# A change to a kernel

A Trainium2 kernel in raw Bass. Each change is traced through the code before it is run; then its result is given, and at the end why.

## The inputs

From the reference program:

~~~python
D_MODEL = 1024
BATCH = 1
SEQ = 1024
DEPTH = 1
N_ATTN_HEADS = 8
ATTN_HEAD_DIM = 64
N_KV_GROUPS = 2
Q_LORA_RANK = 256
N_IDX_HEADS = 8
IDX_HEAD_DIM = 64
TOPK_MAX = 256
Q_BLOCK = 128
N_BUCKETS = 32
MAX_DISTANCE = 128
N_REC_HEADS = 4
REC_HEAD_DIM = 128
CHUNK = 64
FFN_HIDDEN = -(-8 * D_MODEL // (3 * 256)) * 256
ATTN_WIDTH = N_ATTN_HEADS * ATTN_HEAD_DIM
KV_WIDTH = N_KV_GROUPS * ATTN_HEAD_DIM
IDX_Q_WIDTH = N_IDX_HEADS * IDX_HEAD_DIM
REC_WIDTH = N_REC_HEADS * REC_HEAD_DIM
IN_SPLITS = [Q_LORA_RANK, KV_WIDTH, KV_WIDTH, IDX_HEAD_DIM, N_IDX_HEADS,
             REC_WIDTH, REC_WIDTH, REC_WIDTH, REC_WIDTH, 2 * D_MODEL]
IN_WIDTH = sum(IN_SPLITS)
IN_POINTS = [int(p) for p in np.cumsum(IN_SPLITS)[:-1]]
EPS = 1e-6
kernel_name = "hybrid_dsa_hgrn2_gated_block"
_drawn_inputs = setup_inputs
def setup_inputs(seed: int = 0) -> dict:
    key = jax.random.key(seed)
    ks = jax.random.split(key, 20)
    f32 = jnp.float32
    def w(k, shape, fan_in):
        return jax.random.normal(k, shape, f32) * (fan_in ** -0.5)
    def gain(k, shape):
        return 1.0 + 0.02 * jax.random.normal(k, shape, f32)
    return {
        "x": jax.random.normal(ks[0], (BATCH, SEQ, D_MODEL), f32),
        "c": jax.random.normal(ks[1], (BATCH, D_MODEL), f32),
        "w_ada": w(ks[2], (DEPTH, D_MODEL, 6 * D_MODEL), D_MODEL),
        "b_ada": 0.02 * jax.random.normal(ks[3], (DEPTH, 6 * D_MODEL), f32),
        "norm1_w": gain(ks[4], (DEPTH, D_MODEL)),
        "w_in": w(ks[5], (DEPTH, D_MODEL, IN_WIDTH), D_MODEL),
        "q_norm_w": gain(ks[6], (DEPTH, Q_LORA_RANK)),
        "w_uq": w(ks[7], (DEPTH, Q_LORA_RANK, ATTN_WIDTH), Q_LORA_RANK),
        "w_uq_idx": w(ks[8], (DEPTH, Q_LORA_RANK, IDX_Q_WIDTH), Q_LORA_RANK),
        "rel_bias": 0.5 * jax.random.normal(ks[9], (N_BUCKETS, N_ATTN_HEADS), f32),
        "lb_logits": 0.5 * jax.random.normal(ks[10], (DEPTH + 1, REC_WIDTH), f32),
        "rec_norm_w": gain(ks[11], (DEPTH, REC_HEAD_DIM)),
        "w_branch_attn": w(ks[12], (DEPTH, ATTN_WIDTH, D_MODEL), ATTN_WIDTH),
        "w_branch_rec": w(ks[13], (DEPTH, REC_WIDTH, D_MODEL), REC_WIDTH),
        "w_out": w(ks[14], (DEPTH, D_MODEL, D_MODEL), D_MODEL),
        "norm2_w": gain(ks[15], (DEPTH, D_MODEL)),
        "w_ffn_gate": w(ks[16], (DEPTH, D_MODEL, FFN_HIDDEN), D_MODEL),
        "w_ffn_up": w(ks[17], (DEPTH, D_MODEL, FFN_HIDDEN), D_MODEL),
        "w_ffn_down": w(ks[18], (DEPTH, FFN_HIDDEN, D_MODEL), FFN_HIDDEN),
        "final_norm_w": gain(ks[19], (D_MODEL,)),
    }
def setup_inputs(seed=0):
    import zlib
    import numpy as np
    out = dict(_drawn_inputs(seed))
    spreads = {}
    factors = {'norm1_w': 5.87,
     'q_norm_w': 8.0,
     'lb_logits': 5.801,
     'rec_norm_w': 8.0,
     'norm2_w': 15.811,
     'final_norm_w': 7.777,
     'rel_bias': 6.254}
    for name, (base, spread) in spreads.items():
        noise = np.random.default_rng([zlib.crc32(name.encode()), seed]).standard_normal(out[name].shape)
        drawn = base * np.exp(spread * noise) if base else spread * noise
        out[name] = __import__('jax').numpy.asarray(drawn.astype(out[name].dtype))
    for name, factor in factors.items():
        out[name] = (out[name] * factor).astype(out[name].dtype)
    return out
~~~

## The kernel

This version passes the check below. Parts that the changes do not touch are left out, as marked.

~~~python
import math
from contextlib import ExitStack
import numpy as np
import concourse.bass as bass
from concourse import mybir
F32 = mybir.dt.float32
F32R = mybir.dt.float32r
I32 = mybir.dt.int32
U8 = mybir.dt.uint8
ALU = mybir.AluOpType
ACT = mybir.ActivationFunctionType
AX = mybir.AxisListType
P = 128
SEQ = 1024
D = 1024
KD = D // P
NT = SEQ // P
HALF = 512
NH = 8
HD = 64
LORA = 256
NIH = 8
TOPK = 256
NB = 32
MAXD = 128
RH = 4
# ... lines 27 to 39 left out
        self.fills, self.last = [0] * slots, [(None, None)] * slots
# ... lines 41 to 58 left out
def build(nc, ctx, T):
# ... lines 60 to 80 left out
    hT_hi, hT_lo = rounded("hT_hi", A0, KD, SEQ), rounded("hT_lo", B0, KD, SEQ)
# ... lines 82 to 96 left out
    sgT = [at(G0 + 1024 * i, SEQ) for i in range(2)]
    rqT = [at(G0 + 2048 + 1024 * i, SEQ) for i in range(2)]
    kkT = at(G0 + 4096, SEQ)
    cumT = at(G0 + 5120, SEQ)
    expT = [at(G0 + 6144 + 1024 * i, SEQ) for i in range(2)]
    zT = [at(G0 + 8192 + 1024 * i, SEQ) for i in range(2)]
    bias_rev = at(G0 + 8192, NH, 256)
    flip = at(G0 + 10240, P)
    qaT = at(G0 + 10240, SEQ)
    gb_rows = at(G0 + 11264, 2, D)
    mask_wide = at(G0 + 11264, 8, P)
    kl_tok = at(G0 + 11264, NT, P)
    pT_rec = at(G0 + 12288, NT, P)
# ... lines 110 to 159 left out
    lvl_mask = sb("lvl_mask", [P, 8, P], U8)
    bias8 = sb("bias8", [P, NH, 256])
    early_at = [arena_base + 4 * (H0 + 2 * SEQ), nc.sbuf_base - 4 * 2 * SEQ]
    e_hi = [nc.alloc_sbuf_tensor_at(f"e_hi{i}", [P, SEQ], F32R, offset=o) for i, o in enumerate(early_at)]
    e_lo = [nc.alloc_sbuf_tensor_at(f"e_lo{i}", [P, SEQ], F32R, offset=o + 4 * SEQ) for i, o in enumerate(early_at)]
# ... lines 165 to 174 left out
    pp = [ctx.enter_context(nc.psum_tensor(f"pp{i}", [P, 1024], F32)) for i in range(4)]
    bank = [pp[i // 2][:, (i % 2) * 512:(i % 2) * 512 + 512] for i in range(8)]
# ... lines 177 to 205 left out
    pj_full = sem("pj_full")
    pj_free = sem("pj_free")
# ... lines 208 to 235 left out
    e_lo_ready = sem("e_lo_ready")
    rows_used = sem("rows_used")
    ks_full = sem("ks_full")
    ks_read = sem("ks_read")
# ... lines 240 to 243 left out
    kk_ready = sem("kk_ready")
    g_ready = sem("g_ready")
    cum_ready = sem("cum_ready")
    diff_ready = sem("diff_ready")
    exp_ready = sem("exp_ready")
    z_ready = sem("z_ready")
    kl_full = sem("kl_full")
    kl_free = sem("kl_free")
    u_full = sem("u_full")
    state_ready = sem("state_ready")
    lv_full = sem("lv_full")
    lv_free = sem("lv_free")
    ro_full = sem("ro_full")
# ... lines 257 to 316 left out
    G_UQ = G_UQI + 8
    G_RFQ = [G_UQ + 8, G_UQ + 12, G_UQ + 24, G_UQ + 36]
    G_GATE = [g + 4 for g in G_RFQ[1:]]
# ... lines 320 to 329 left out
    E = {}
    def plan_split(name, src, dst):
        s = len(ring.order) % 2
        E[name] = len(E)
# ... lines 334 to 343 left out
        plan_tile(("rf", h), C_RF + h * P)
        plan_tile(("rq", h), C_RQ + h * P)
    def plan_gates(q):
        for j in range(4):
            plan_tile(("gate", q, j), C_GATE + (4 * q + j) * P)
# ... lines 349 to 351 left out
    for name, done in (("uqi", G_UQI + 8), ("uq", G_UQ + 8)):
        slot = len(ring.order) % 2
        ring.add(name, slot, T["w_uq_idx" if name == "uqi" else "w_uq"][0].rearrange("(k p) c -> p k c", p=P), ring_uq[slot], (pj_full, done))
    plan_rf_rq(0)
    plan_rows("ri", [(C_RI, RW)])
    plan_rf_rq(1)
    plan_rows("rg", [(C_RG, RW)])
# ... lines 359 to 365 left out
    E_NAMES = list(E)
    E_GROUP = {"k0": G_B, "k1": G_B + 2, "ki": G_B + 4}
    for h in range(RH):
        E_GROUP[("rf", h)], E_GROUP[("rq", h)] = G_RFQ[h], G_RFQ[h] + 2
    for q in range(4):
        E_GROUP.update({("gate", q, j): G_GATE[q] + 2 * j for j in range(4)})
    E_USED = [(pj_full, E_GROUP[n] + 2) if n in E_GROUP else (rows_used, 4 * ("a", "ri", "rg").index(n[0]) + n[1] + 1) for n in E_NAMES]
    def split_views(name):
        e, s = E[name], ring.slot[name]
        if name[0] == "a":
            cut = lambda ap: ap.rearrange("p (k c) -> p k c", c=512)[:, :, 0:LORA + P + NIH]
            return ring_uq[s][:, :, 0:LORA + P + NIH], cut(e_hi[e % 2]), cut(e_lo[e % 2])
        return ring_buf[:, s].rearrange("p k c -> p (k c)"), e_hi[e % 2][:, :], e_lo[e % 2][:, :]
# ... lines 379 to 387 left out
    def split_hi(act, n, i=0, per=0):
# ... lines 389 to 391 left out
        act.activation(w_hi[n % 2][:, :], raw[:, n % 4, :], ACT.Copy).then_inc(hi_ready, 1)
    def split_lo(dve, n, i=0, per=0):
        dve.wait_ge(hi_ready, i * per + (n + 1))
        dve.tensor_tensor(w_lo[n % 2][:, :], raw[:, n % 4, :], w_hi[n % 2][:, :].bitcast(F32), ALU.subtract).then_inc(lo_ready, 1)
    def split_product(out, pairs, start=True, stop=True):
        for k, (ah, al, bh, bl) in enumerate(pairs):
            nc.tensor.matmul(out, ah, bh, start=start and k == 0, stop=False)
            nc.tensor.matmul(out, ah, bl, start=False, stop=False)
# ... lines 400 to 405 stand in the diff
    for b, h in ITEMS:
        PT_GROUPS.append(PT_GROUPS[-1] + (b + 4) // 4)
    @block.sync
    def _(sp):
        rows = [
            (V_C, T["c"].rearrange("o (r p) -> (o r) p", p=P), 8),
# ... lines 412 to 423 left out
        def load(name):
# ... lines 425 to 427 left out
            for to, of in zip(dst, src) if isinstance(dst, list) else [(dst, src)]:
                sp.dma_start(to, of).then_inc(ring_full[ring.slot[name]], 16)
# ... lines 430 to 439 left out
        sp.wait_ge(pj_full, G_END)
# ... lines 441 to 445 left out
        sp.wait_ge(ro_full, 2 * RH)
        sp.wait_ge(brow_stored, 16)
        sp.dma_start(bias_rev, bass.AP(bias_d.tensor, 0, [[1, P], [384, NH], [1, 256]])).then_inc(bias_loaded, 16)
        for r, c0 in enumerate((2 * D, 5 * D)):
            sp.dma_start(gb_rows[:, r, :], T["b_ada"][:, c0:c0 + D].broadcast_to([P, D])).then_inc(gb_loaded, 16)
# ... lines 451 to 499 left out
        def down_steps(th, steps, i=0):
            for f in steps:
                n = S_DN + th * KF + f
                sp.wait_ge(lo_ready, i * 4 + (n - 3))
                sp.dma_start(raw[:, n % 4, :].unsqueeze(1), wd[:, bass.ds(i * 4 + f, 1), :]).then_inc(raw_full[n % 4], 16)
# ... lines 505 to 507 left out
        for hf in range(2):
# ... lines 509 to 512 left out
        sp.dma_start(fin_row, T["final_norm_w"].rearrange("(o d) -> o d", o=1).broadcast_to([P, D])).then_inc(fin_loaded, 16)
# ... lines 514 to 523 left out
    def _(pool):
# ... lines 525 to 534 left out
        for g in range(0, 16, 2):
            k, hf = divmod(g, 2)
            cols = slice(hf * HALF, (hf + 1) * HALF)
            pool.wait_ge(hT_hi_ready, g + 1)
            pool.tensor_tensor(hT_lo[:, k, cols], h_tmp[g % 4], hT_hi[:, k, cols].bitcast(F32), ALU.subtract).then_inc(hT_lo_even, 1)
        def split_rests(a, b):
            for e in range(E[a], E[b] + 1):
                name = E_NAMES[e]
                raw_tile, hi, lo = split_views(name)
                pool.wait_ge(e_hi_ready, e + 1)
                pool.tensor_tensor(lo, raw_tile, hi.bitcast(F32), ALU.subtract).then_inc(e_lo_ready, 1)
        split_rests(("a", 0), "ki")
        for n, b in enumerate(SCORED):
            pool.wait_ge(sc_added, NIH * (n + 1))
# ... lines 549 to 590 stand in the diff
        pool.affine_select(out=flip, in_=flip, compare_op=ALU.not_equal, fill=1.0, base=1 - P,
                           pattern=[[1, P]], channel_multiplier=1).then_inc(flip_ready, 1)
        pool.wait_ge(bias_ready, 4)
        pool.wait_ge(masks01, 2)
        pool.wait_ge(topk_done, len(SCORED))
        pool.wait_ge(on_ready, 2)
# ... lines 597 to 616 left out
    def _(act):
# ... lines 618 to 622 left out
        def evac(g, out, in_, f=ACT.Copy, **kw):
            act.wait_ge(pj_full, g + 1)
            act.activation(out, in_, f, **kw).then_inc(pj_free, 1)
        hi_done = [0]
        def split_to(last):
            while hi_done[0] <= last:
# ... lines 629 to 636 left out
                act.activation(hi, raw_tile, ACT.Copy).then_inc(e_hi_ready, 1)
                hi_done[0] += 1
        def split_ahead(name):
            split_to(E[name])
            e = E[name] + 1
            if e < len(E) and ring.order.index(E_NAMES[e]) == ring.order.index(name) + 1:
                split_to(e)
        act.wait_ge(vcol_ready, 1)
        act.activation(c_act[:, :], vcol[:, V_C:V_C + KD], ACT.Silu).then_inc(cact_ready, 1)
# ... lines 646 to 655 left out
        act.activation(brow[:, :], bank[6][0:NH, 0:384], ACT.Copy).then_inc(brow_ready, 1)
        for g in range(16):
            k, hf = divmod(g, 2)
            act.wait_ge(tr_free, g + 1)
            act.activation(hT_hi[:, k, hf * HALF:(hf + 1) * HALF], h_tmp[g % 4], ACT.Copy).then_inc(hT_hi_ready, 1)
# ... lines 661 to 668 left out
        for t in range(NT):
# ... lines 670 to 676 left out
            act.activation(wi[:, t, :], ps[:, 384:392], ACT.Copy, scale=(NIH ** -0.5) * (HD ** -0.5)).then_inc(ks_read, 1)
# ... lines 678 to 684 left out
        for m in range(4):
            for hf in range(2):
                g = G_UQI + 2 * m + hf
                evac(g, qiT[:, m, hf * HALF:(hf + 1) * HALF], bank[g % 2])
# ... lines 689 to 698 left out
        def to_dram(g, f, dst, in_=None):
            n = spills[0]
            spills[0] += 1
            if n >= 2:
                act.wait_ge(spilled[n % 2], 16 * (n // 2))
            if in_ is None:
                evac(g, spill[n % 2], bank[g % 2], f)
                act.wait_ge(pj_free, g + 1)
            else:
                act.activation(spill[n % 2], in_, f).then_inc(ks_read, 1)
                act.wait_ge(ks_read, g)
            act.dma_start(dst, spill[n % 2]).then_inc(spilled[n % 2], 16)
        qD = q_d.rearrange("(m p) t -> m p t", p=P)
        for m in range(4):
            for hf in range(2):
                to_dram(G_UQ + 2 * m + hf, ACT.Copy, qD[m, :, hf * HALF:(hf + 1) * HALF])
        def rfq(h):
            for k, (dst, f) in enumerate(((sgT[h % 2], ACT.Sigmoid), (rqT[h % 2], ACT.Silu))):
                split_ahead((("rf", "rq")[k], h))
                for hf in range(2):
                    g = G_RFQ[h] + 2 * k + hf
                    evac(g, dst[:, hf * HALF:(hf + 1) * HALF], bank[g % 2], f)
        def logf(h):
            act.wait_ge(f_ready, h + 1)
            act.wait_ge(kk_ready, h + 1)
            act.activation(sgT[h % 2], sgT[h % 2], ACT.Ln).then_inc(g_ready, 1)
        def exponentials(h, u):
            n = h * UNITS + u
            if u == 0:
                if n >= 2:
                    act.wait_ge(z_ready, n - 1)
                act.activation(expT[n % 2], cumT, ACT.Exp).then_inc(exp_ready, 1)
            else:
                act.wait_ge(diff_ready, h * (UNITS - 1) + u)
                act.activation(expT[n % 2], expT[n % 2], ACT.Exp).then_inc(exp_ready, 1)
        def rec_start(h):
            act.wait_ge(cum_ready, h + 1)
            a3 = cumT.rearrange("p (c t) -> p c t", t=P)
            act.activation(decay[:, :].unsqueeze(2), a3[:, :, P - 1:P], ACT.Exp).then_inc(act_step, 1)
# ... lines 738 to 763 stand in the diff
        for t in range(NT):
            wait_rows(1, t)
            act.activation(ri_tok[:, t, :], bank[t], ACT.Copy).then_inc(ks_read, 1)
        rfq(1)
        split_to(E[("gate", 0, 0)])
        rgD = rg_d.rearrange("(t p) c -> t p c", p=P)
# ... lines 770 to 788 stand in the diff
        act.activation(rstd[:, 32:64], ss[:, 32:64], ACT.Sqrt).then_inc(std3_done, 1)
        for n in range(8):
            h, k = divmod(n, 2)
            act.wait_ge(rt_full, n + 1)
            act.activation(rec_hi[:, h, k * HALF:(k + 1) * HALF], bank[2 + n % 2], ACT.Copy,
                           scale=vcol[:, V_RN:V_RN + 1]).then_inc(rt_free, 1)
        for j in range(4):
            act.wait_ge(bias_full, j + 1)
            act.activation(bias8[:, 2 * j:2 * j + 2, :], bank[j % 2].rearrange("p (h j) -> p h j", h=2), ACT.Copy).then_inc(bias_ready, 1)
# ... lines 798 to 807 left out
        def unload(i):
# ... lines 809 to 811 left out
            for k in range((b + 4) // 4):
# ... lines 813 to 815 left out
                act.activation(pT[i % 2][:, 4 * k:4 * k + n, :], bank[6 + g % 2][:, 0:n * P].rearrange("p (c t) -> p c t", t=P),
                               ACT.Copy).then_inc(pt_free, 1)
        def attn_out(b):
            act.wait_ge(at_full, b + 1)
            act.activation(attn_hi[:, :, ORDER[b] * P:(ORDER[b] + 1) * P], bank[b % 2].rearrange("p (c t) -> p c t", t=P), ACT.Copy).then_inc(attn_hi_ready, 1)
# ... lines 821 to 830 left out
        def stationary_hi(st, src):
            hi = mix_hi if st < ST_DN else hid_hi
            act.activation(hi[st % 2][:, :], src, ACT.Copy).then_inc(st_hi, 1)
# ... lines 834 to 854 left out
        for g in range(2 * KD):
# ... lines 856 to 861 left out
            act.activation(h2_hi[:, k, hf * HALF:(hf + 1) * HALF], h2_tmp[g % 2], ACT.Copy).then_inc(h2_hi_ready, 1)
        def two_hidden(i):
            for j in range(2):
                for hf in range(2):
# ... lines 866 to 871 left out
                    act.activation(silu_buf[2 * j + hf], bank[4 * j + hf], ACT.Silu).then_inc(silu_ready, 1)
# ... lines 873 to 904 left out
    def _(pe):
        def use(name):
            pe.wait_ge(ring_full[ring.slot[name]], ring.full[name])
        def product(out, pairs):
            for k, (a, b) in enumerate(pairs):
                last = pe.matmul(out, a, b, start=(k == 0), stop=(k == len(pairs) - 1))
            return last
        def turn4(dst, tiles):
            for c, a in enumerate(tiles):
                last = pe.transpose(dst[:, c * P:(c + 1) * P], a, ident[:, :])
# ... lines 915 to 921 left out
        def ada_chunk(j, out):
            for q in range(4):
                use(("ada", j, q))
                for k in range(2):
                    last = pe.matmul(out, c_wide[:, 2 * q + k, :], ring_uq[ring.slot[("ada", j, q)]][:, k, :], start=(q + k == 0), stop=(q == 3 and k == 1))
                last.then_inc(ada_done, 1)
# ... lines 928 to 938 left out
        def token_major(n, name, width):
            for q in range(4):
                e = E[(name, q)]
                pe.wait_ge(e_lo_ready, e + 1)
                hi, lo = (w[e % 2].rearrange("p (k c) -> p k c", c=512) for w in (e_hi, e_lo))
                for t in range(NT):
                    cols = slice(t * P, (t + 1) * P)
                    last = split_product(bank[t][:, 0:width], [(hT_hi[:, 2 * q + k, cols], hT_lo[:, 2 * q + k, cols], hi[:, k, 0:width], lo[:, k, 0:width])
                                                               for k in range(2)], q == 0, q == 3)
                    if t == NT - 1:
                        last.then_inc(rows_used, 1)
                    elif q == 3:
                        last.then_inc(ks_full, 1)
# ... lines 952 to 956 left out
        def featmajor(g0, w, rhs, kn):
            for hf in range(2):
                g = g0 + hf
                pe.wait_ge(pj_free, g - 1)
                product(bank[g % 2], [(w(k), rhs[:, k, hf * HALF:(hf + 1) * HALF]) for k in range(kn)]).then_inc(pj_full, 1)
        def one_tile(name, g0):
            e = E[name]
            pe.wait_ge(e_lo_ready, e + 1)
            for hf in range(2):
                g = g0 + hf
                if g >= 2:
                    pe.wait_ge(pj_free, g - 1)
                if g < 2:
# ... lines 970 to 977 stand in the diff
        for m, name in enumerate(("k0", "k1", "ki")):
            one_tile(name, G_B + 2 * m)
        pe.wait_ge(cqn_ready, 1)
        for n in range(4):
            g = TR_CQ + n
# ... lines 983 to 990 left out
        pe.wait_ge(pj_free, G_UQI + 8)
        for i, (b, h) in enumerate([(b, h) for b in SCORED for h in range(NIH)]):
# ... lines 993 to 995 left out
            for c0 in range(0, n, HALF):
                c1 = min(n, c0 + HALF)
                last = pe.matmul(pp[1 + i % 2][:, c0:c1], qiT[lo:lo + HD, h // 2, b * P:(b + 1) * P], kiT[lo:lo + HD, c0:c1], start=True, stop=True)
            last.then_inc(sc_full, 1)
        use("uq")
        w_q = ring_uq[ring.slot["uq"]]
        for m in range(4):
            featmajor(G_UQ + 2 * m, lambda k: w_q[:, k, m * P:(m + 1) * P], cqT, 2)
# ... lines 1004 to 1011 stand in the diff
                pe.wait_ge(sc_relu, len(SCORED) * NIH)
                pe.wait_ge(ks_read, 3 * NT)
# ... lines 1014 to 1038 stand in the diff
                    pairs = [(pT_rec[:, c, :], ri_tok[:, c, h * P:(h + 1) * P])]
                    if c:
# ... lines 1041 to 1049 stand in the diff
        token_major(1, "ri", RW)
        rfq(1)
# ... lines 1052 to 1073 stand in the diff
        pe.wait_ge(on_ready, 2)
        for n in range(2 * RH):
            h, k = divmod(n, 2)
            if n >= 2:
                pe.wait_ge(rt_lo, n - 1)
            turn4(bank[2 + n % 2], [rg_tok[:, 4 * k + c, h * P:(h + 1) * P] for c in range(4)]).then_inc(rt_full, 1)
        pe.wait_ge(rt_lo, 2 * RH)
# ... lines 1081 to 1090 left out
        def scores(i):
# ... lines 1092 to 1095 left out
            for c0 in range(0, n, HALF):
                c1 = min(n, c0 + HALF)
                last = pe.matmul(pp[1 + i % 2][:, c0:c1], qT[lo:lo + HD, h // 2, b * P:(b + 1) * P], kt[lo:lo + HD, c0:c1], start=True, stop=True)
            last.then_inc(s_full, 1)
# ... lines 1100 to 1107 left out
        def weigh(i):
            b, h = ITEMS[i]
            pe.wait_ge(pt_free, PT_GROUPS[i + 1])
            turn_of = i // NH
            if h == 0 and turn_of >= 2:
                pe.wait_ge(attn_lo_ready, turn_of - 1)
            product(bank[turn_of % 2][:, h * HD:(h + 1) * HD],
                    [(pT[i % 2][:, c, :], v_tok[:, c, (h // 4) * HD:(h // 4 + 1) * HD]) for c in range(b + 1)]).then_inc(pv_full, 1)
# ... lines 1116 to 1118 left out
        for i in range(len(ITEMS) + 2):
# ... lines 1120 to 1123 left out
            if i >= 2:
                weigh(i - 2)
# ... lines 1126 to 1129 left out
        for m in range(KD):
# ... lines 1131 to 1133 left out
            for r, (hi, lo) in enumerate(((attn_hi, attn_lo), (rec_hi, rec_lo))):
                for hf in range(2):
                    cols = slice(hf * HALF, (hf + 1) * HALF)
                    w = [slice((4 * r + k) * P, (4 * r + k + 1) * P) for k in range(4)]
                    last = split_product(bank[4 * (m % 2) + 2 * r + hf],
                                         [(w_hi[m % 2][:, w[k]], w_lo[m % 2][:, w[k]], hi[:, k, cols], lo[:, k, cols]) for k in range(4)])
                last.then_inc(w_used if r else y_full, 1)
        def rows(n, ah, al, full, start=False, stop=False, gated=None):
            for t in range(4):
# ... lines 1143 to 1145 left out
                for dh in range(2):
                    cols = slice(dh * HALF, (dh + 1) * HALF)
                    last = split_product(bank[2 * t + dh], [(ah[:, a], al[:, a], w_hi[n % 2][:, cols], w_lo[n % 2][:, cols])], start, stop)
                if t == 3:
                    last.then_inc(w_used, 1)
                elif stop:
                    last.then_inc(full, 1)
# ... lines 1153 to 1165 left out
        def hidden(j, m, hf, i=0):
# ... lines 1167 to 1171 left out
            last = split_product(bank[4 * j + 2 * m + hf],
# ... lines 1173 to 1204 left out
    def _(dve):
# ... lines 1206 to 1216 left out
        dve.tensor_copy(c_wide[:, :, :], c_act[:, :].unsqueeze(2).broadcast_to([P, KD, P])).then_inc(cwide_ready, 1)
# ... lines 1218 to 1220 left out
        dve.tensor_scalar(ss[:, 8:16], ss[:, 0:8], 1.0 / D, EPS, ALU.mult, ALU.add).then_inc(ssum1, 1)
# ... lines 1222 to 1225 left out
        dve.tensor_tensor(lb_e[:, RH:2 * RH], lb1, lb[:, :], ALU.subtract).then_inc(lb_ready, 1)
        dve.wait_ge(std1_done, 1)
        link(dve.reciprocal(rstd[:, 8:16], rstd[:, 0:8]))
        for t in range(NT):
            dve.tensor_scalar(x_tok[:, t, :], x_tok[:, t, :], rstd[:, 8 + t:9 + t], None, ALU.mult).then_inc(xn_ready, 1)
# ... lines 1231 to 1234 left out
        dve.tensor_scalar(one_lb[:, :], lb[:, :], -1.0, 1.0, ALU.mult, ALU.add).then_inc(lb_ready, 1)
# ... lines 1236 to 1250 left out
        def rest_odd(g):
            k, hf = divmod(g, 2)
            cols = slice(hf * HALF, (hf + 1) * HALF)
            dve.wait_ge(hT_hi_ready, g + 1)
            dve.tensor_tensor(hT_lo[:, k, cols], h_tmp[g % 4], hT_hi[:, k, cols].bitcast(F32), ALU.subtract).then_inc(hT_lo_odd, 1)
        for g in range(16):
# ... lines 1257 to 1263 left out
            dve.tensor_scalar(h_tmp[g % 4], bank[2 + g % 4], gain1[:, k:k + 1], mod[:, k:k + 1], ALU.mult, ALU.add).then_inc(tr_free, 1)
# ... lines 1265 to 1267 left out
        dve.wait_ge(ks_read, NT)
        dve.tensor_scalar(ss[:, 24:32], ss[:, 16:24], 1.0 / LORA, EPS, ALU.mult, ALU.add).then_inc(ssum2, 1)
        dve.wait_ge(std2_done, 1)
        link(dve.reciprocal(rstd[:, 24:32], rstd[:, 16:24]))
        dve.tensor_tensor(cq_tok, cq_tok, rstd[:, 24:32].unsqueeze(2).broadcast_to([P, NT, LORA]), ALU.mult).then_inc(cqn_ready, 1)
        for n in range(4):
# ... lines 1274 to 1276 left out
            dve.tensor_scalar(cqT[:, kk, hf * HALF:(hf + 1) * HALF], bank[2 + g % 4], vcol[:, V_QN + kk:V_QN + kk + 1], None,
                              ALU.mult).then_inc(tr_free, 1)
        topk_steps = [0, 0, 0]
        i = 0
        for b in SCORED:
            n = P * (b + 1)
            for h in range(NIH):
                dve.wait_ge(sc_relu, i + 1)
                if h == 0:
                    ins = dve.tensor_scalar(W[b], relu_buf[i % 2][:, 0:n], wi[:, b, h:h + 1], None, ALU.mult)
                else:
                    dve.wait_ge(sc_added, i)
                    ins = dve.scalar_tensor_tensor(W[b], relu_buf[i % 2][:, 0:n], wi[:, b, h:h + 1], W[b], ALU.mult, ALU.add)
                ins.then_inc(sc_added, 1)
                i += 1
        def topk(blocks, first=0, last=TOPK // 8):
            for b in blocks:
                dve.wait_ge(sc_masked, b - SCORED[0] + 1)
            for r in range(first, last):
                for j, b in enumerate(blocks):
                    if topk_steps[j]:
                        dve.wait_ge(topk_step, topk_steps[j])
                    dve.max(top8[:, 8 * j:8 * j + 8], W[b]).then_inc(topk_step, 1)
                    topk_steps[2] += 1
                    topk_steps[j] = topk_steps[2]
                for j, b in enumerate(blocks):
                    dve.wait_ge(topk_step, topk_steps[j])
                    dve.match_replace(out=W[b], in_to_replace=top8[:, 8 * j:8 * j + 8], in_values=W[b], imm_value=PICKED).then_inc(topk_step, 1)
                    topk_steps[2] += 1
                    topk_steps[j] = topk_steps[2]
            if last < TOPK // 8:
                return
            for j, b in enumerate(blocks):
                dve.wait_ge(topk_step, topk_steps[j])
                dve.tensor_scalar(W[b], W[b], (PICKED + NONCAUSAL) / 2, MASKED, ALU.is_gt, ALU.mult).then_inc(topk_done, 1)
        def cumulate(h):
            dve.wait_ge(g_ready, h + 1)
# ... lines 1314 to 1357 stand in the diff
                add = bank[4 + c // 4][:, (c % 4) * P:(c % 4 + 1) * P]
                if c == 0:
                    link(dve.tensor_copy(states[:, 1, :], add))
                else:
                    ins = dve.scalar_tensor_tensor(states[:, c + 1, :], states[:, c, :], decay[:, c:c + 1], add, ALU.mult, ALU.add)
                    if c < NT - 2:
# ... lines 1364 to 1387 stand in the diff
        dve.wait_ge(std3_done, 1)
        link(dve.reciprocal(rstd[:, 32:64], rstd[:, 32:64]))
        o3 = at(F0, NT * RH, P)
        dve.tensor_tensor(o3, o3, rstd[:, 32:64].unsqueeze(2).broadcast_to([P, NT * RH, P]), ALU.mult).then_inc(on_ready, 1)
        dve.wait_ge(on_ready, 1)
        dve.wait_ge(rg_loaded, 16)
        dve.tensor_tensor(rg_tok, ri_tok, rg_tok, ALU.mult).then_inc(on_ready, 1)
# ... lines 1395 to 1401 left out
        for n in range(2 * RH):
            h, k = divmod(n, 2)
            cols = slice(k * HALF, (k + 1) * HALF)
            dve.wait_ge(rt_free, n + 1)
            dve.scalar_tensor_tensor(rec_lo[:, h, cols], bank[2 + n % 2], vcol[:, V_RN:V_RN + 1], rec_hi[:, h, cols].bitcast(F32),
                                     ALU.mult, ALU.subtract).then_inc(rt_lo, 1)
        link(dve.tensor_tensor(mod[:, 16:32], mod[:, 16:32], vcol[:, V_BADA + 24:V_BADA + 40], ALU.add))
        link(dve.tensor_scalar(gain2[:, :], mod[:, 24:32], 1.0, None, ALU.add))
        link(dve.tensor_tensor(gain2[:, :], gain2[:, :], vcol[:, V_N2:V_N2 + KD], ALU.mult))
# ... lines 1411 to 1427 left out
        def attn_norm(b):
# ... lines 1429 to 1432 left out
            dve.tensor_tensor(attn_tok.rearrange("p (h c) -> p h c", c=HD), bank[b % 2].rearrange("p (h c) -> p h c", c=HD),
                              rinv[:, :].unsqueeze(2).broadcast_to([P, NH, HD]), ALU.mult).then_inc(o_read, 1)
        def attn_rest(b):
            dve.wait_ge(attn_hi_ready, b + 1)
            cols = slice(ORDER[b] * P, (ORDER[b] + 1) * P)
            dve.tensor_tensor(attn_lo[:, :, cols], bank[b % 2].rearrange("p (c t) -> p c t", t=P), attn_hi[:, :, cols].bitcast(F32),
                              ALU.subtract).then_inc(attn_lo_ready, 1)
# ... lines 1440 to 1460 left out
        def stationary_lo(st, src, i=0):
            hi, lo = (mix_hi, mix_lo) if st < ST_DN else (hid_hi, hid_lo)
            dve.wait_ge(st_hi, i * 4 + (st + 1))
            dve.tensor_tensor(lo[st % 2][:, :], src, hi[st % 2][:, :].bitcast(F32), ALU.subtract).then_inc(st_lo, 1)
        def gate_rows(t, full, last_step, tmp, gate, gated, added):
# ... lines 1466 to 1471 left out
            dve.tensor_tensor(tmp[t % 2], pp[t % 4][:, :], gate, ALU.mult).then_inc(gated, 1)
        def gate_res(t):
            gate_rows(t, res_full, S_WO + KD * (t // 4 + 1), res_tmp, g1_row, res_gated, x1_ready)
        def norm2(hf):
            dve.wait_ge(sq4_done, 4 * hf + 4)
            dve.tensor_scalar(ss[:, 8 + 4 * hf:12 + 4 * hf], ss[:, 4 * hf:4 * hf + 4], 1.0 / D, EPS, ALU.mult, ALU.add).then_inc(ssum4, 1)
# ... lines 1478 to 1481 left out
            for t in range(4 * hf, 4 * hf + 4):
                dve.tensor_scalar(xn2[t], x1[:, t, :], rstd[:, 8 + t:9 + t], None, ALU.mult).then_inc(xn2_ready, 1)
# ... lines 1484 to 1506 left out
        def h2_rest(g):
            hf, k = divmod(g, KD)
            cols = slice(hf * HALF, (hf + 1) * HALF)
            dve.wait_ge(h2_hi_ready, g + 1)
            dve.tensor_tensor(h2_lo[:, k, cols], h2_tmp[g % 2], h2_hi[:, k, cols].bitcast(F32), ALU.subtract).then_inc(h2_ready, 1)
        for hf in range(2):
# ... lines 1513 to 1599 left out
~~~

## The check

Each version is built for the chip and then run in the instruction-level simulator with its race detector on. The run must end, and the outputs must be finite and agree with the reference within bounds. A version can fail by a data race, a semaphore race, a deadlock, NaN or inf, wrong values, a read of memory that it has not written, or a refusal by the build. The simulator fills memory that was never written with NaN and refuses most reads of bytes that still belong to an earlier tile. The race detector takes semaphore waits and drains, with what follows from them, as order. Queue order serves between TensorE's matmuls and transposes, except in the row-tile case below; on another engine it does not order a compute instruction's write after an earlier compute instruction's read, whatever the distance. It also counts as data races, when nothing orders them, two engines on one PSUM bank and 32-partition quadrant, reads included; two matmuls from different row tiles of one tiling mode into one bank and quadrant; and two Pool instructions in which different Q7 cores both read or both write the same 16 partitions, the cores being counted from each operand's start partition. A wait on an engine's compute instruction covers its earlier compute instructions. Most reads of SBUF or PSUM bytes last written under another tensor's name are refused, padding included.

## Change 1, to the kernel above

~~~diff
--- before.py
+++ after.py
@@ -400,6 +400,16 @@
             last = nc.tensor.matmul(out, al, bh, start=False, stop=stop and k == len(pairs) - 1)
         return last
     UNITS = 9
+    LV = 9
+    REC_TILES = [("gate", 0, j) for j in range(4)] + [("rf", 2), ("rq", 2)] + [("gate", 1, j) for j in range(4)] + [("rf", 3), ("rq", 3)]
+    REC_TILES += [("gate", q, j) for q in (2, 3) for j in range(4)]
+    REC_FIRST = [0, 12, 22, 32]
+    REC_PRE = [4, 2, 2, 2]
+    def half_after(h, i):
+        x = REC_FIRST[h] + REC_PRE[h] + i
+        return [x] if x < (REC_FIRST + [2 * len(REC_TILES)])[h + 1] else []
+    def halves_before(h):
+        return range(REC_FIRST[h], REC_FIRST[h] + REC_PRE[h])
     ORDER = list(reversed(range(NT)))
     ITEMS = [(b, h) for b in ORDER for h in range(NH)]
     PT_GROUPS = [0]
@@ -549,42 +559,56 @@
             diag = W[b][:, b * P:(b + 1) * P]
             pool.affine_select(out=diag, in_=diag, compare_op=ALU.is_ge, fill=NONCAUSAL, base=0,
                                pattern=[[-1, P]], channel_multiplier=1).then_inc(sc_masked, 1)
-        for h in range(RH):
-            if h == 0:
-                split_rests(("rf", 0), ("rq", 0))
+        def forget(h):
             pool.wait_ge(lb_ready, 1)
             pool.wait_ge(pj_free, G_RFQ[h] + 2)
             pool.tensor_scalar(sgT[h % 2], sgT[h % 2], one_lb[:, h:h + 1], lb[:, h:h + 1], ALU.mult, ALU.add).then_inc(f_ready, 1)
+        def keep(h):
             pool.wait_ge(f_ready, h + 1)
             if h:
                 pool.wait_ge(ro_full, 2 * h)
             pool.tensor_scalar(kkT, sgT[h % 2], -1.0, 1.0, ALU.mult, ALU.add).then_inc(kk_ready, 1)
-            if h == 0:
-                split_rests(("ri", 0), ("gate", 0, 3))
-            if h == 1:
-                split_rests(("rf", 2), ("gate", 1, 3))
-            if h == 2:
-                split_rests(("rf", 3), ("gate", 2, 3))
-            if h == 3:
-                split_rests(("gate", 3, 0), ("gate", 3, 3))
-            pool.wait_ge(cum_ready, h + 1)
+        def rest_of_next(x):
+            if x % 2 == 0 and x // 2 + 1 < len(REC_TILES):
+                split_rests(REC_TILES[x // 2 + 1], REC_TILES[x // 2 + 1])
+        def differences(h, u):
             a3 = cumT.rearrange("p (c t) -> p c t", t=P)
-            for u in range(1, UNITS):
-                n = h * UNITS + u
-                if n >= 2:
-                    pool.wait_ge(z_ready, n - 1)
-                e = expT[n % 2]
-                if u == 1:
-                    pool.tensor_tensor(e.rearrange("p (c t) -> p c t", t=P), a3[:, :, P - 1:P].broadcast_to([P, NT, P]), a3,
-                                       ALU.subtract).then_inc(diff_ready, 1)
-                    continue
-                m = P >> (u - 1)
-                a4 = cumT.rearrange("p (b two m) -> p b two m", two=2, m=m)
-                e4 = e.rearrange("p (b two m) -> p b two m", two=2, m=m)
-                nb = SEQ // (2 * m)
-                ref = a4[:, :, 0, m - 1:m].broadcast_to([P, nb, m])
-                pool.tensor_tensor(e4[:, :, 0, :], ref, a4[:, :, 0, :], ALU.subtract)
-                pool.tensor_tensor(e4[:, :, 1, :], a4[:, :, 1, :], ref, ALU.subtract).then_inc(diff_ready, 1)
+            n = h * UNITS + u
+            if n >= 2:
+                pool.wait_ge(z_ready, n - 1)
+            e = expT[n % 2]
+            if u == 1:
+                pool.wait_ge(cum_ready, h + 1)
+                pool.tensor_tensor(e.rearrange("p (c t) -> p c t", t=P), a3[:, :, P - 1:P].broadcast_to([P, NT, P]), a3,
+                                   ALU.subtract).then_inc(diff_ready, 1)
+                return
+            m = P >> (u - 1)
+            a4 = cumT.rearrange("p (b two m) -> p b two m", two=2, m=m)
+            e4 = e.rearrange("p (b two m) -> p b two m", two=2, m=m)
+            nb = SEQ // (2 * m)
+            ref = a4[:, :, 0, m - 1:m].broadcast_to([P, nb, m])
+            pool.tensor_tensor(e4[:, :, 0, :], ref, a4[:, :, 0, :], ALU.subtract)
+            pool.tensor_tensor(e4[:, :, 1, :], a4[:, :, 1, :], ref, ALU.subtract).then_inc(diff_ready, 1)
+        split_rests(("rf", 0), ("rq", 0))
+        forget(0)
+        keep(0)
+        split_rests(("ri", 0), ("rg", 1))
+        forget(1)
+        split_rests(("rg", 2), ("gate", 0, 0))
+        for h in range(RH):
+            if h:
+                keep(h)
+                if h + 1 < RH:
+                    forget(h + 1)
+            for x in halves_before(h):
+                rest_of_next(x)
+            differences(h, 1)
+            differences(h, 2)
+            for i in range(UNITS):
+                if i + 3 < UNITS:
+                    differences(h, i + 3)
+                for x in half_after(h, i):
+                    rest_of_next(x)
         pool.wait_ge(ro_full, 2 * RH)
         pool.memset(flip, 0.0).then_inc(pool_step, 1)
         pool.wait_ge(pool_step, 3)
@@ -738,26 +762,30 @@
             steps[0] += 1
             exponentials(h, 0)
             exponentials(h, 1)
-        def rec(h):
-            for u in range(2, UNITS):
-                exponentials(h, u)
-                if u == 2:
-                    for k in range(2):
-                        act.wait_ge(kl_full, 2 * h + k + 1)
-                        act.activation(kl_tok[:, 4 * k:4 * k + 4, :], bank[2 + k].rearrange("p (c t) -> p c t", t=P),
-                                       ACT.Copy).then_inc(kl_free, 1)
+        def last_keys(h):
+            for k in range(2):
+                act.wait_ge(kl_full, 2 * h + k + 1)
+                act.activation(kl_tok[:, 4 * k:4 * k + 4, :], bank[2 + k].rearrange("p (c t) -> p c t", t=P),
+                               ACT.Copy).then_inc(kl_free, 1)
+        def rec_out(h):
             for k in range(2):
                 act.wait_ge(ro_full, 2 * h + k + 1)
                 act.activation(ri_tok[:, 4 * k:4 * k + 4, h * P:(h + 1) * P], bank[2 + k].rearrange("p (c t) -> p c t", t=P),
                                ACT.Copy).then_inc(ro_free, 1)
         gT = gates_d.rearrange("(m p) t -> m p t", p=P)
-        def gates(q):
-            for j in range(8):
-                if j == 6:
-                    rec_start(q)
-                if j % 2 == 0:
-                    split_ahead(("gate", q, j // 2))
-                to_dram(G_GATE[q] + j, ACT.Sigmoid, gT[4 * q + j // 2, :, (j % 2) * HALF:(j % 2 + 1) * HALF])
+        def half(x):
+            name, hf = REC_TILES[x // 2], x % 2
+            cols = slice(hf * HALF, (hf + 1) * HALF)
+            g = G_GATE[0] + x
+            if hf == 0:
+                split_ahead(name)
+            if name[0] == "gate":
+                to_dram(g, ACT.Sigmoid, gT[4 * name[1] + name[2], :, cols])
+            elif name[0] == "rf":
+                evac(g, sgT[name[1] % 2][:, cols], bank[g % 2], ACT.Sigmoid)
+            else:
+                act.wait_ge(z_ready, (name[1] - 1) * UNITS)
+                evac(g, rqT[name[1] % 2][:, cols], bank[g % 2], ACT.Silu)
         rfq(0)
         logf(0)
         split_to(E[("rf", 1)])
@@ -770,19 +798,22 @@
         for t in range(NT):
             wait_rows(2, t)
             to_dram(2 * NT + t + 1, ACT.Silu, rgD[t], bank[t])
-        gates(0)
-        rec(0)
-        logf(1)
-        rfq(2)
-        gates(1)
-        rec(1)
-        logf(2)
-        rfq(3)
-        gates(2)
-        rec(2)
-        logf(3)
-        gates(3)
-        rec(3)
+        for h in range(RH):
+            if h:
+                logf(h)
+            for x in halves_before(h):
+                half(x)
+                if x == REC_FIRST[h]:
+                    rec_start(h)
+            exponentials(h, 2)
+            for i in range(UNITS):
+                if i == 0:
+                    last_keys(h)
+                if i + 3 < UNITS:
+                    exponentials(h, i + 3)
+                for x in half_after(h, i):
+                    half(x)
+            rec_out(h)
         act.wait_ge(ro_free, 2 * RH)
         act.activation(o_sq, ri_tok.rearrange("p t c -> p (t c)"), ACT.Square).then_inc(osq_ready, 1)
         act.wait_ge(ssum3, 1)
@@ -970,8 +1001,6 @@
                     pe.wait_ge(ks_read, g + 1)
                 if g - G_RFQ[1] in (0, 1):
                     pe.wait_ge(ks_read, NT + 1 + g % 2)
-                if g - G_GATE[0] in (0, 1):
-                    pe.wait_ge(ks_read, 2 * NT + 1 + g % 2)
                 cols = slice(hf * HALF, (hf + 1) * HALF)
                 split_product(bank[g % 2], [(e_hi[e % 2][:, k * P:(k + 1) * P], e_lo[e % 2][:, k * P:(k + 1) * P],
                                              hT_hi[:, k, cols], hT_lo[:, k, cols]) for k in range(KD)]).then_inc(pj_full, 1)
@@ -1004,8 +1033,38 @@
         def rfq(h):
             one_tile(("rf", h), G_RFQ[h])
             one_tile(("rq", h), G_RFQ[h] + 2)
-        def rec(h):
-            q, nz = rqT[h % 2], 8 * h
+        def half(x):
+            name, hf = REC_TILES[x // 2], x % 2
+            e, g = E[name], G_GATE[0] + x
+            cols = slice(hf * HALF, (hf + 1) * HALF)
+            if hf == 0:
+                pe.wait_ge(e_lo_ready, e + 1)
+            pe.wait_ge(pj_free, g - 1)
+            if x < 2:
+                pe.wait_ge(ks_read, 2 * NT + 1 + g % 2)
+            split_product(bank[g % 2], [(e_hi[e % 2][:, k * P:(k + 1) * P], e_lo[e % 2][:, k * P:(k + 1) * P],
+                                         hT_hi[:, k, cols], hT_lo[:, k, cols]) for k in range(KD)]).then_inc(pj_full, 1)
+        def level(h, u):
+            nz = 8 * h
+            if u == 0:
+                for k in range(2):
+                    if h:
+                        pe.wait_ge(lv_free, LV * h - 1 + k)
+                    for c in range(4 * k, 4 * k + 4):
+                        last = pe.matmul(bank[6 + k][:, (c % 4) * P:(c % 4 + 1) * P], kkT[:, c * P:(c + 1) * P], rqT[h % 2][:, c * P:(c + 1) * P],
+                                         start=True, stop=True)
+                    last.then_inc(lv_full, 1)
+                return
+            m = P >> u
+            z = zT[(nz + u) % 2]
+            later = z.rearrange("p (c b two m) -> p c b two m", c=NT, two=2, m=m)
+            pe.wait_ge(z_ready, h * UNITS + u + 2)
+            pe.wait_ge(lv_free, LV * h + max(u, 2))
+            for c in range(NT):
+                last = pe.matmul(bank[6 + u % 2][:, c * 64:(c + 1) * 64], z[:, c * P:(c + 1) * P], later[:, c, :, 1, :], start=True, stop=True)
+            last.then_inc(lv_full, 1)
+        def rec_first(h):
+            nz = 8 * h
             if h:
                 pe.wait_ge(ro_free, 2 * h)
             else:
@@ -1014,25 +1073,14 @@
             pe.wait_ge(z_ready, h * UNITS + 2)
             for k in range(2):
                 turn4(bank[2 + k], [zT[nz % 2][:, c * P:(c + 1) * P] for c in range(4 * k, 4 * k + 4)]).then_inc(kl_full, 1)
-            def level(u):
-                a, r = (kkT, q) if u == 0 else (zT[(nz + u) % 2],) * 2
-                for k in range(2):
-                    g = 16 * h + 2 * u + k
-                    if g >= 2:
-                        pe.wait_ge(lv_free, g - 1)
-                    for c in range(4 * k, 4 * k + 4):
-                        last = pe.matmul(bank[6 + k][:, (c % 4) * P:(c % 4 + 1) * P], a[:, c * P:(c + 1) * P], r[:, c * P:(c + 1) * P], start=True, stop=True)
-                    last.then_inc(lv_full, 1)
-            level(0)
+        def rec_adds(h):
             pe.wait_ge(kl_free, 2 * h + 2)
             for k in range(2):
                 for c in range(4 * k, min(4 * k + 4, NT - 1)):
                     last = pe.matmul(bank[4 + k][:, (c % 4) * P:(c % 4 + 1) * P], kl_tok[:, c, :], ri_tok[:, c, h * P:(h + 1) * P], start=True, stop=True)
                 last.then_inc(u_full, 1)
-            for u in range(1, 8):
-                pe.wait_ge(z_ready, h * UNITS + u + 2)
-                level(u)
-            pe.wait_ge(lv_free, 16 * h + 16)
+        def rec_last(h):
+            pe.wait_ge(lv_free, LV * h + LV)
             pe.wait_ge(state_ready, h + 1)
             for k in range(2):
                 for c in range(4 * k, 4 * k + 4):
@@ -1041,9 +1089,6 @@
                         pairs.append((qaT[:, c * P:(c + 1) * P], states[:, c, :]))
                     last = product(bank[2 + k][:, (c % 4) * P:(c % 4 + 1) * P], pairs)
                 last.then_inc(ro_full, 1)
-        def gates(q):
-            for j in range(4):
-                one_tile(("gate", q, j), G_GATE[q] + 2 * j)
         rfq(0)
         pe.wait_ge(pj_free, G_RFQ[1])
         pe.wait_ge(sc_relu, len(SCORED) * NIH)
@@ -1052,22 +1097,26 @@
         pe.wait_ge(pj_free, G_RFQ[1] + 4)
         pe.wait_ge(ks_read, 2 * NT)
         token_major(2, "rg", RW)
-        gates(0)
-        rec(0)
-        rfq(2)
-        gates(1)
-        rec(1)
-        rfq(3)
-        gates(2)
-        rec(2)
-        gates(3)
-        rec(3)
+        for h in range(RH):
+            for x in halves_before(h):
+                half(x)
+            for i in range(UNITS):
+                if i == 0:
+                    rec_first(h)
+                if i == 1:
+                    rec_adds(h)
+                if i < UNITS - 1:
+                    level(h, i)
+                else:
+                    rec_last(h)
+                for x in half_after(h, i):
+                    half(x)
         pe.wait_ge(pj_free, G_END)
         for j in range(4, 8):
             if j >= 6:
                 pe.wait_ge(mod_read, j - 1)
             ada_chunk(j, bank[j % 2])
-        pe.wait_ge(lv_free, 16 * RH)
+        pe.wait_ge(lv_free, LV * RH)
         for j in range(8, 12):
             ada_chunk(j, bank[j - 4])
         pe.wait_ge(ro_free, 2 * RH)
@@ -1314,44 +1363,46 @@
             if h:
                 dve.wait_ge(ro_full, 2 * h)
             dve.tensor_tensor_scan(cumT, scan_gate[:, :], sgT[h % 2], 0.0, ALU.mult, ALU.add).then_inc(cum_ready, 1)
-        def rec(h):
+        def weigh(h, u):
             q, nz = rqT[h % 2], 8 * h
-            def weigh(u):
-                n = h * UNITS + u
-                dve.wait_ge(exp_ready, n + 1)
-                e = expT[n % 2]
-                if u == 0:
-                    if h:
-                        dve.wait_ge(ro_full, 2 * h)
-                    else:
-                        dve.wait_ge(pj_free, G_RFQ[h] + 4)
-                    dve.tensor_tensor(qaT, q, e, ALU.mult).then_inc(z_ready, 1)
-                    return
-                z = zT[(nz + u - 1) % 2]
-                if u == 1:
-                    dve.wait_ge(kk_ready, h + 1)
-                    if h:
-                        dve.wait_ge(lv_full, 16 * h)
-                    dve.tensor_tensor(z, kkT, e, ALU.mult).then_inc(z_ready, 1)
-                    return
-                if u == 3:
-                    dve.wait_ge(kl_full, 2 * h + 2)
-                elif u > 3:
-                    dve.wait_ge(lv_full, 16 * h + 2 * (u - 2))
-                m = P >> (u - 1)
-                z4, e4, k4, q4 = (a.rearrange("p (b two m) -> p b two m", two=2, m=m) for a in (z, e, kkT, q))
-                dve.tensor_tensor(z4[:, :, 0, :], k4[:, :, 0, :], e4[:, :, 0, :], ALU.mult)
-                dve.tensor_tensor(z4[:, :, 1, :], q4[:, :, 1, :], e4[:, :, 1, :], ALU.mult).then_inc(z_ready, 1)
-            def place(u):
+            n = h * UNITS + u
+            dve.wait_ge(exp_ready, n + 1)
+            e = expT[n % 2]
+            if u == 0:
+                if h:
+                    dve.wait_ge(ro_full, 2 * h)
+                dve.wait_ge(pj_free, G_RFQ[h] + 4)
+                dve.tensor_tensor(qaT, q, e, ALU.mult).then_inc(z_ready, 1)
+                return
+            z = zT[(nz + u - 1) % 2]
+            if u == 1:
+                dve.wait_ge(kk_ready, h + 1)
+                if h:
+                    dve.wait_ge(lv_full, LV * h)
+                dve.tensor_tensor(z, kkT, e, ALU.mult).then_inc(z_ready, 1)
+                return
+            if u == 3:
+                dve.wait_ge(kl_full, 2 * h + 2)
+            elif u > 3:
+                dve.wait_ge(lv_full, LV * h + u - 1)
+            m = P >> (u - 1)
+            z4, e4, k4, q4 = (a.rearrange("p (b two m) -> p b two m", two=2, m=m) for a in (z, e, kkT, q))
+            dve.tensor_tensor(z4[:, :, 0, :], k4[:, :, 0, :], e4[:, :, 0, :], ALU.mult)
+            dve.tensor_tensor(z4[:, :, 1, :], q4[:, :, 1, :], e4[:, :, 1, :], ALU.mult).then_inc(z_ready, 1)
+        def place(h, u):
+            if u == 0:
                 for k in range(2):
-                    g = 16 * h + 2 * u + k
-                    dve.wait_ge(lv_full, g + 1)
-                    dve.copy_predicated(pT_rec[:, 4 * k:4 * k + 4, :], lvl_mask[:, u, :].unsqueeze(1).broadcast_to([P, 4, P]),
+                    dve.wait_ge(lv_full, LV * h + k + 1)
+                    dve.copy_predicated(pT_rec[:, 4 * k:4 * k + 4, :], lvl_mask[:, 0, :].unsqueeze(1).broadcast_to([P, 4, P]),
                                         bank[6 + k].rearrange("p (c t) -> p c t", t=P)).then_inc(lv_free, 1)
-            for u in range(3):
-                weigh(u)
-            weigh(3)
-            place(0)
+                return
+            m = P >> u
+            to = pT_rec.rearrange("p c (b two m) -> p c b two m", two=2, m=m)[:, :, :, 1, :]
+            mask = lvl_mask[:, u, :].rearrange("p (b two m) -> p b two m", two=2, m=m)[:, :, 1, :]
+            dve.wait_ge(lv_full, LV * h + u + 2)
+            dve.copy_predicated(to, mask.unsqueeze(1).broadcast_to([P, NT, P // (2 * m), m]),
+                                bank[6 + u % 2].rearrange("p (c b m) -> p c b m", c=NT, m=m)).then_inc(lv_free, 1)
+        def carry(h):
             for c in range(NT - 1):
                 if c % 4 == 0:
                     dve.wait_ge(u_full, 2 * h + c // 4 + 1)
@@ -1364,24 +1415,25 @@
                         link(ins)
                     else:
                         ins.then_inc(state_ready, 1)
-            for u in range(4, UNITS):
-                place(u - 3)
-                weigh(u)
-            place(6)
-            place(7)
         topk((2, 3))
         cumulate(0)
         topk((4, 5))
-        rec(0)
-        cumulate(1)
-        topk((6, 7), 0, 14)
-        rec(1)
-        cumulate(2)
-        topk((6, 7), 14, 28)
-        rec(2)
-        cumulate(3)
-        topk((6, 7), 28)
-        rec(3)
+        for h in range(RH):
+            if h:
+                cumulate(h)
+            topk((6, 7), 8 * h, 8 * h + 1)
+            for u in range(4):
+                weigh(h, u)
+            place(h, 0)
+            topk((6, 7), 8 * h + 1, 8 * h + 2)
+            carry(h)
+            for u in range(4, UNITS):
+                place(h, u - 3)
+                weigh(h, u)
+                topk((6, 7), 8 * h + u - 2, 8 * h + u - 1)
+            place(h, 6)
+            place(h, 7)
+            topk((6, 7), 8 * h + 7, 8 * h + 8)
         dve.wait_ge(osq_ready, 1)
         link(dve.tensor_reduce(ss[:, 32:64], o_sq.rearrange("p (n c) -> p n c", c=P), AX.X, ALU.add))
         dve.tensor_scalar(ss[:, 32:64], ss[:, 32:64], 1.0 / P, EPS, ALU.mult, ALU.add).then_inc(ssum3, 1)
~~~

### Trace

1. The hunks in order.
 - Schedule tables: `LV = 9`, `REC_TILES`, `REC_FIRST`, `REC_PRE`.
 - Pool: `forget`, `keep`, `rest_of_next`, `differences` interleaved (sgT, kkT, expT, e_lo).
 - Act: `last_keys`, `rec_out`, `half`, and the head loop.
 - PE: the `ks_read` wait leaves `one_tile`; `half`, `level`, `rec_first`, `rec_adds`, `rec_last` come in. Levels 1 to 7 now fill half-width columns of one bank, `6 + u % 2`.
 - PE order, and the final wait `LV * RH`.
 - DVE: `weigh`, `place`, `carry`. `place` for u >= 1 is a single instruction over all chunks.
 - DVE order: `topk` rounds spread between steps.

2. Tables. The tiles number 4+2+4+2+8 = 20, so x runs 0 to 39. With G_RFQ offsets 8, 12, 24, 36 from G_UQ, G_GATE[0] is offset 16. x=8 gives 24 (rf 2), x=12 gives 28 (gate 1), x=20 gives 36 (rf 3), and x=24 gives 40. Head 0 takes 0..3, then 4..11. Head 1 takes 12, 13, then 14..21. Head 2 takes 22, 23, then 24..31. Head 3 takes 32, 33, then 34..39. Every half appears once on PE and Act, with matching group numbers.

3. Is the wait removed from `one_tile` lost? `half` has `if x < 2: pe.wait_ge(ks_read, 2 * NT + 1 + g % 2)`, which covers banks 0 and 1. For banks 2 to 7 at head 0, `rec_first` retains `pe.wait_ge(ks_read, 3 * NT)`. Closed.

4. Early writes to sgT and rqT. rf 2 goes to sgT[0] at head 0, i=4 and 5. Act has passed `kk_ready` 1 in `logf(0)` and `cum_ready` 1 in `rec_start(0)`, so both readers are done. rq 2 goes to rqT[0] at x=10 after `z_ready` 9. Level (0,0) on PE precedes the `pj_full` of x=10. Could that `z_ready` wait hang? z_ready 9 needs weigh(0,8), which needs exp 9 (issued at i=5) and lv_full 7 (level 5), both earlier than half 10. rf 3 at head 1, i=6 and 7 has `cum_ready` 2, and rq 3 at x=22 waits z_ready 18. No cycle.

5. Pool. `forget` runs in the order 0,1,2,3, so `keep(h)` waiting f_ready h+1 is exact. `keep(h)` waits ro_full 2h before overwriting kkT. `differences(h,1)` has n=9h+1 and waits z_ready n-1, which is weigh n-2, the last reader of that expT slot. u=8 is the same. Rests: after x=0, tile 1; after x=36, tile 19; x=38 gives nothing. Tile 0 is covered by `split_rests(("rg", 2), ("gate", 0, 0))`. Whether Act's `split_ahead` splits the next tile depends on ring order planned in lines left out, so no fault rests on it.

6. Level counts. Level 0 increments lv_full twice, levels 1..7 once each, totalling 9. After level u the count is 9h+u+2. weigh(u) writes z for level u-1 over level u-3's slot, which needs 9h+u-1, and `LV * h + u - 1` is that. For u=8, 7 means level 5, on zT[1]. At u=3 the earlier reader is the transpose, covered by kl_full. u=1 waits 9h for the previous head.

7. PSUM reuse. Level u overwrites level u-2's bank. place(u-2) brings lv_free to 9h+u, and the wait is `LV * h + max(u, 2)`. Level 1 on bank 7 needs both level 0 copies, 2. The next head's level 0 waits 9h-1 for bank 6 (place 6) and 9h for bank 7 (place 7). Both match. Banks 4 and 5: `rec_last` of the previous head waited state_ready before `rec_adds`. Banks 2 and 3 have ro_free and kl_free.

8. Shapes. Level 1: m=64, moving [P,1,64]. Level 4: m=8, [P,8,8]. Level 7: m=1, [P,64,1]. Each gives 64 columns, and eight chunks fill 512, one bank. `to` is [P,8,b,m], as are mask and data, with three free dims at most. Each chunk's matmul is a whole group with start=True. The Trainium skill's PSUM page says that clears bits, not data, so earlier chunks remain. Only later-half queries are written, the columns a level contributes. Does each lie at its query? c*64 + b*m + offset maps to (c, b, 1, offset). It does.

9. Is the sequence of writes into pT_rec ordered? The old code wrote bank k's four chunks per instruction, and level u on bank k waited `lv_free, g - 1`, which was place(u-1) on the same chunks. So place(u) was ordered after place(u-1) through PE. The new level u waits only for place(u-2), since the banks alternate. Each place now spans all eight chunks.

10. Most neighbours are covered otherwise. For u=4..8 the DVE order is place(u-3), weigh(u), one topk round. A round issues two `max` and then waits on their own topk_step, and that wait covers the earlier DVE instructions. Place(5) is therefore complete before place(6). Place(0) to place(1) has a round too.

11. The last pair is `place(h, 6)` then `place(h, 7)`, with no round between. The only wait between them is `dve.wait_ge(lv_full, LV * h + 7 + 2)`, so 9 at head 0. The ninth increment is level 7, which waited z_ready 9 (weigh 8, issued before place 6) and lv_free 7 (place 5). Place 6 is the increment to 8. Could another chain carry it? PE half(10) before level 7 waits for Act's evacuation of half 8, and Act waits on z_ready, never lv_free. The state_ready wait comes only in `rec_last`. None includes place 6.

12. Do the two touch common bytes? Place 6 has m=2 and writes queries with q mod 4 in {2,3}. Place 7 has m=1 and writes odd q. Both access q mod 4 = 3 in every chunk, for example column 3, partition 0. The predicates select different keys, but the written patterns overlap. The check takes only waits and drains as order outside TensorE. The Trainium skill's VectorE page likewise says the pipeline gap between two Vector instructions is no data-visibility fence. That leaves a write against a write with nothing ordering them, recurring for all four heads.

13. Remaining places. `rec_last` waits lv_free 9h+9 before reading pT_rec. The next head's place(0) follows a level issued after `rec_last`. `carry` keeps its links. topk rounds run 8h to 8h+7, ending at 32 in head 3, where `topk_done` is emitted. The decay rewrite waits cum_ready h+1, behind the previous `carry`. The final lv_free wait is 36 = 4*9.

14. Weighing: counts, slots and values agree, and no hang appears. The one open pair is place 6 and place 7 on pT_rec at head 0, whose order on one in-order queue would give right values but has no semaphore behind it. The forecast is a data race report there. The doubt is whether the detector accepts two neighbouring Vector writes by queue order.

Verdict before the run: it fails with a data race (chance of passing: 35 in 100).

### Result

The version deadlocked.

~~~text
DeadlockException: Deadlock detected!
simulate(): machine quiescent with 53 timeline(s) still parked — deadlock:
  core 0 I-1523: parked on SemWait { wait: SyncWait { sync_type: semaphore, id: 170, ant_name: Some("diff_ready"), wait_mode: sem_ge_imm, wait_value: Some(1), wait_reg: None }, receive_overhead_ns: 8 }
  core 0 I-211: parked on SemWait { wait: SyncWait { sync_type: semaphore, id: 159, ant_name: Some("e_lo_ready"), wait_mode: sem_ge_imm, wait_value: Some(22), wait_reg: None }, receive_overhead_ns: 0 }
  core 0 I-4257: parked on SemWait { wait: SyncWait { sync_type: semaphore, id: 129, ant_name: Some("pj_free"), wait_mode: sem_ge_imm, wait_value: Some(32), wait_reg: None }, receive_overhead_ns: 29 }
~~~

## Trying a fix

ScalarE is parked on `diff_ready` 1, in `exponentials(0, 1)`, called by `rec_start(0)` right after `half(0)`. PE's `pj_free` 32 fits `half(3)`, which needs the evacuation in `half(1)`. SP's parked `e_lo_ready` 22 is likely a load behind `("gate", 0, 2)`, entry 21 of `E`. Pool emits `differences(0, 1)` only after `rest_of_next(0)` to `rest_of_next(3)`. `rest_of_next(2)` needs that tile's `e_hi_ready`, which ScalarE gives only in `half(2)`: a cycle. The changed Pool loop set it off. Pool has to subtract after the first half, as ScalarE does; this keeps the planned overlap. Heads 1 to 3 have no second rest there. Steps 11 and 12's unordered `place(h, 6)` and `place(h, 7)` lie behind it; a `lv_free` wait orders them.

~~~diff
--- before.py
+++ after.py
@@ -603,5 +603,6 @@
             for x in halves_before(h):
                 rest_of_next(x)
-            differences(h, 1)
+                if x == REC_FIRST[h]:
+                    differences(h, 1)
             differences(h, 2)
             for i in range(UNITS):
@@ -1401,4 +1402,5 @@
             mask = lvl_mask[:, u, :].rearrange("p (b two m) -> p b two m", two=2, m=m)[:, :, 1, :]
             dve.wait_ge(lv_full, LV * h + u + 2)
+            dve.wait_ge(lv_free, LV * h + u + 1)
             dve.copy_predicated(to, mask.unsqueeze(1).broadcast_to([P, NT, P // (2 * m), m]),
                                 bank[6 + u % 2].rearrange("p (c b m) -> p c b m", c=NT, m=m)).then_inc(lv_free, 1)
~~~

Pool's `differences(0, 1)` now needs only `cum_ready` 1 and tile 1's rest, both reachable before `rec_start(0)` ends, so `half(1)` and `half(2)` follow. The new Vector wait counts two increments from `place(h, 0)` and one from each later place: `9h + u + 1` is exactly the predecessor's, issued earlier, so it cannot hang. The risk is a later fault resting on left-out ring order or on buffers overlapping the prolonged `topk`. A pass is likelier than not. Chance of passing: 77 in 100.

The patched version passed the check.

The run confirms that the earlier `differences(h, 1)` ends the hang; the patched version was not run on a chip. It cures the fault and keeps the interleaving. The added `lv_free` wait was not run alone, so the passing run does not show that the check needed it. For u below 7 it repeats order that the `topk` rounds already give. Assigning `e_lo_ready` 22 to SP guessed at left-out load lines. The sentence that the changed Pool loop set the hang off is wrong. The earlier Pool also split the rests up to `("gate", 0, 3)` before its first subtraction; what is new is that ScalarE calls `rec_start(0)` right after `half(0)`, before it has split `("gate", 0, 2)`. Moving Pool's subtraction is therefore one way to break the cycle; a later `rec_start(0)`, after `half(2)`, would break it too.

## Why change 1 failed

An in-order queue must not hold back a post behind a wait for something that its partner makes only after receiving that post. In the earlier kernel, Act split `("gate", 0, 3)` ahead at `j == 4`, before `rec_start` at `j == 6`, so Pool's early splits could finish.

A chip would hang too. The hang guide in the Trainium skill names unsatisfiable semaphore waits as a cause.

The trace in hindsight. Step 5 failed. It checked that Pool splits each tile once, then closed with "so no fault rests on it". It never set Pool's `rest_of_next(2)` and `differences(0, 1)` beside Act's `half(0)`, `rec_start(0)`, `half(2)`.

Step 4's "No cycle" covered the waits of the early `sgT` and `rqT` writes, yet step 14 widened it to "no hang appears". The printed bodies of `halves_before`, `rest_of_next`, `rec_start` and `split_ahead` were enough: even if Act splits one tile ahead, it has only reached `("gate", 0, 1)` when it blocks.

Steps 9 to 12 named a missing order between `place(h, 6)` and `place(h, 7)`. The deadlock came before those instructions, so no run shows whether the detector would have reported the pair. The patched version's `LV * h + u + 1` is 8 at head 0's level 7, exactly the count after place 6.

To carry over. When a change interleaves work across in-order engine queues, write the queues' waits and increments side by side for the first trip of each loop and for every later trip whose order differs. Check that no engine waits for a product its partner makes only after waiting for something this engine has yet to post.
